# A change to a kernel

A Trainium2 kernel in raw Bass. Each change is traced through the code before it is run; then its result is given, and at the end why.

## The inputs

From the reference program:

~~~python
D_MODEL = 1024
BATCH = 1
SEQ = 512
DEPTH = 1
CTX_LEN = 256
GRID_W = 64
NORM_EPS = 1e-6
RW_HEAD = 64
RW_HEADS = D_MODEL // RW_HEAD
RW_DIM = RW_HEADS * RW_HEAD
RW_DECAY_LORA = 64
RW_AAA_LORA = 64
RW_GATE_LORA = 128
RW_GN_EPS = 64e-5
RW_COLS = 3 * RW_DIM + 2 * RW_DECAY_LORA + 2 * RW_AAA_LORA + RW_GATE_LORA
RW_SPLITS = (RW_DIM, 2 * RW_DIM, 3 * RW_DIM, 3 * RW_DIM + 2 * RW_DECAY_LORA, 3 * RW_DIM + 2 * RW_DECAY_LORA + 2 * RW_AAA_LORA)
SSM_DIM = 2 * D_MODEL
SSM_HEAD = 64
SSM_HEADS = SSM_DIM // SSM_HEAD
SSM_GROUPS = 4
SSM_HPG = SSM_HEADS // SSM_GROUPS
SSM_STATE = 128
SSM_CONV = 5
SSM_CHUNK = 128
SSM_BC = SSM_GROUPS * SSM_STATE
SSM_CONV_DIM = SSM_DIM + 2 * SSM_BC
SSM_COLS = SSM_DIM + SSM_CONV_DIM + 2 * SSM_HEADS
GATE_COLS = 2 * D_MODEL
N_IN = RW_COLS + SSM_COLS + GATE_COLS
IN_SPLITS = (RW_COLS, RW_COLS + SSM_COLS)
N_EXPERTS = 16
EXPERT_FF = 1024
EC_CAPACITY = 2
F32 = jnp.float32
RET_HEADS = 4
RET_DK = 128
GDN_HEADS = 4
GDN_DK = 128
def setup_inputs(seed=0):
    out = dict(first_inputs(seed))
    for name, value in second_inputs(seed + 1).items():
        if name != "x":
            out[name + "_2"] = value
    return out
def setup_inputs(seed=0):
    import zlib
    import numpy as np
    out = dict(_drawn_inputs(seed))
    spreads = {}
    factors = {'norm2_post': 7.26,
     'rw_w2': 2.853,
     'rw_a0': 2.948,
     'rw_ln_w': 5.894,
     'rw_ln_b': 4.918,
     'ssm_conv_b': 2.711,
     'ssm_d': 4.277,
     'ssm_norm': 3.924,
     'mod_b_2': 3.171,
     'norm_mix_w_2': 6.648,
     'gdn_a_log_2': 3.306,
     'gdn_norm_w_2': 8.0,
     'norm_ffn_w_2': 4.952,
     'b_group_2': 7.866,
     'b_router_2': 27.464}
    for name, (base, spread) in spreads.items():
        noise = np.random.default_rng([zlib.crc32(name.encode()), seed]).standard_normal(out[name].shape)
        drawn = base * np.exp(spread * noise) if base else spread * noise
        out[name] = jnp.asarray(drawn.astype(out[name].dtype))
    for name, factor in factors.items():
        out[name] = (out[name] * factor).astype(out[name].dtype)
    return out
~~~

## The kernel

This version passes the check below. Parts that the changes do not touch are left out, as marked.

~~~python
from contextlib import ExitStack, contextmanager
import numpy as np
import concourse.bass as bass
from concourse import mybir
F32 = mybir.dt.float32
U32 = mybir.dt.uint32
ALU = mybir.AluOpType
ACT = mybir.ActivationFunctionType
AX = mybir.AxisListType
P = 128
D = 1024
KC = D // P
SEQ, CTX = 512, 256
NT = CTX + SEQ
# ... lines 15 to 19 left out
RW_NCH = NT // RW_C
RW_CC = CTX // RW_C
# ... lines 22 to 49 left out
def constants():
    i = np.arange(P)
    row, col = i[:, None], i[None, :]
    same = row // RW_C == col // RW_C
# ... lines 54 to 62 left out
    parts["chunk_start"] = np.broadcast_to((np.arange(NT) % RW_C != 0) * 1.0, (P, NT))
# ... lines 64 to 68 left out
    at, where = 0, {}
# ... lines 70 to 73 left out
def level_masks():
    i = np.arange(P)
    row, col = i[:, None], i[None, :]
# ... lines 77 to 82 left out
    where = {name: (P * n, P * n + P) for n, name in enumerate(parts)}
# ... lines 84 to 90 left out
def shift(dve, link, ps, bank, dst, mu0, mu1, rest, with_ctx):
    streams = [(dst[:, CTX:NT], ps[:, bank, :], SEQ)] if with_ctx else [(dst, ps[:, bank, :], SEQ)]
    if with_ctx:
        streams.append((dst[:, 0:CTX], ps[:, bank + 1, 0:CTX], CTX))
# ... lines 95 to 98 left out
def opening(nc, consts, cs, a, hT, xw, xa, xg, ahead):
    NTT, NB, NM = NT // P, 4, 2
    cst = lambda name: consts[:, WHERE[name][0]:WHERE[name][1]]
    tile = lambda t: slice(P * t, P * t + P)
    halves = lambda k: ((slice(CTX, NT), 0), (slice(0, CTX), 1))
    with ExitStack() as keep:
# ... lines 105 to 107 left out
        bias, g = sb("op_bias", [P, 2 * KC]), sb("op_g", [P, KC])
# ... lines 109 to 112 left out
        mus, rest, pre = sb("op_mu", [P, 3, 2]), sb("op_rest", [P, 3]), sb("op_pre", [P, 2, NT])
        ps = keep.enter_context(nc.psum_tensor("op_ps", [P, 8, 512], F32, allow_name_mangling=True))
        tbank = lambda t, h: 2 * (t % 2) + h
        with stage(nc) as (s, block, _):
# ... lines 117 to 119 left out
            def _(sp):
                sp.dma_start(craw[:, :, :], a["cvec"]).then_inc(s.c_in, 16)
                sp.dma_start(consts[:, :], a["consts"]).then_inc(s.consts_in, 16)
                for j in range(NB):
                    if j == NB - 1:
                        sp.dma_start(bias[:, :], a["ada_cols"]).then_inc(s.cols_in, 16)
                        sp.dma_start(g[:, :], a["norm1_pre"]).then_inc(s.cols_in, 16)
                    sp.dma_start(modw[:, j, :, :], a["ada"][j]).then_inc(slab_in[j], 16)
                    for t in range(2 * j, min(2 * j + 2, NTT)):
                        src = a["ctx"][tile(t), :] if t < CTX // P else a["x"][tile(t - CTX // P), :]
                        sp.dma_start(x[:, t, :], src).then_inc(x_in[t], 16)
# ... lines 131 to 135 left out
            def _(pe):
# ... lines 137 to 157 left out
                def lora(b):
# ... lines 159 to 165 left out
                    for k in range(KC):
                        if b == 0:
                            pe.wait_ge((s.scaled_by_dve, s.scaled_by_act)[k % 2], k // 2 + 1)
                        pe.matmul(ps[:, bank, :], w[:, k, tile(b)], hT[:, k, CTX:NT], start=k == 0, stop=k == KC - 1)
                    for k in range(KC):
                        mm = pe.matmul(ps[:, bank + 1, 0:CTX], w[:, k, tile(b)], hT[:, k, 0:CTX], start=k == 0, stop=k == KC - 1)
# ... lines 172 to 184 left out
            def _(act):
# ... lines 186 to 208 left out
                for k in range(1, KC, 2):
# ... lines 210 to 213 left out
                    for cols, m in halves(k):
                        ins = act.activation(hT[:, k, cols], hT[:, k, cols], ACT.Identity, bias=mods[:, k, m:m + 1], scale=a1[:, k, m:m + 1])
                    ins.then_inc(s.scaled_by_act, 1)
                act.wait_ge(s.shifted, 1)
                act.activation(xw, pre[:, 0, :], ACT.Tanh).then_inc(s.activated, 1)
                act.wait_ge(s.shifted, 3)
                act.activation(xg, pre[:, 1, :], ACT.Sigmoid)
            @block.vector
            def _(dve):
# ... lines 223 to 257 left out
                link(dve.tensor_tensor(mods[:, :, :], ps[:, 4, 0:2 * KC * NM].rearrange("p (k m) -> p k m", m=NM), free_copies(bias[:, :], NM), ALU.add))
# ... lines 259 to 269 left out
                for b in range(3):
# ... lines 271 to 273 left out
                    dst = xa if b == 1 else pre[:, b // 2, :]
                    shift(dve, link, ps, 2 * (b % 2), dst, mus[:, b, 0:1], mus[:, b, 1:2], rest[:, b:b + 1], True)
                    dve.sem_inc(s.shifted, 1)
def rwkv(nc, cst, hT, xw, xa, xg, w, slabs, lora, pars, ya_dram, mods):
# ... lines 278 to 280 left out
    MU, W0, A0, KK, KA, RK, LNW, LNB = 0, 6, 8, 10, 11, 12, 13, 14
# ... lines 282 to 285 left out
    rows = lambda h: slice(64 * h, 64 * h + 64)
# ... lines 287 to 293 left out
    with ExitStack() as keep:
        sb = lambda name, shape: keep.enter_context(nc.sbuf_tensor(name, shape, F32))
        lws = sb("rw_lw", [P, 2, 2, P])
# ... lines 297 to 300 left out
        kc, vc, rc = sb("rw_k", [P, NT]), sb("rw_v", [P, NT]), sb("rw_r", [P, SEQ])
        kk, qq, ee, e1 = (sb(f"rw_{n}", [P, NT]) for n in ("kk", "q", "e", "e1"))
        sgs, aas = sb("rw_sg", [P, 2, NT]), sb("rw_a", [P, 2, NT])
# ... lines 304 to 320 left out
        t1 = tk[:, 12:16, :, 192:256].rearrange("p u h n -> p (u h) n")
        t2 = tk[:, 0:4, :, 192:256].rearrange("p u h n -> p (u h) n")
        cond = sb("rw_cond", [P, KC, 32])
        mw = sb("rw_mod_w", [P, SLOTS, 4 * MW])
        mrow = sb("rw_mod_row", [P, MW])
        ps = keep.enter_context(nc.psum_tensor("rw_ps", [P, 8, 512], F32))
# ... lines 327 to 333 stand in the diff
        product_bank = lambda q: 4 if q else NEAR[0]
        halved = lambda a: a.rearrange("p (d u) n -> p d u n", d=2)
        mod_stores = [(0, 0, 2, 0, 320, 0), (1, 0, 2, 0, 192, 320), (1, 2, 3, 192, 320, 512), (2, 2, 3, 0, 320, 640), (3, 2, 3, 0, 320, 960)]
        NMOD = 16 * len(mod_stores)
        def mod_parts(c):
            for g, r0, r1, lo, hi, at in mod_stores:
                m, first = (mod_a, (c + 4) * 512 + at) if at < 512 else (mod_b, c * 768 + at - 512)
                yield mrow[32 * g + r0:32 * g + r1, lo:hi], m[1][:, first:first + hi - lo].broadcast_to([r1 - r0, hi - lo]), m[2][0:r1 - r0, first:first + hi - lo]
        with stage(nc) as (s, block, _):
# ... lines 343 to 347 left out
            def _(sp):
                def next_pair(p):
# ... lines 350 to 352 left out
                    sp.dma_start(lws[:, p % 2, :, :], lora[p, :, 0:2, :]).then_inc(lora_in[p % 2], 16)
# ... lines 354 to 361 left out
                def mod_bias(c):
# ... lines 363 to 366 left out
                    for row, bias, _ in mod_parts(c):
                        sp.dma_start(row, bias).then_inc(s.mod_bias, 16)
# ... lines 369 to 406 left out
                    pool.memset(xb[:, :, :].rearrange("p i c -> p (i c)")[:, 0:1024:33], -1.0).then_inc(s.xb_set, 1)
            @block.tensor
            def _(pe):
                where = {(1, 0): ps[:, 0, :], (1, 1): ps[:, 3, 0:256], (2, 0): ps[:, 1, :], (2, 1): ps[:, 3, 256:512], (0, 0): ps[:, 2, :]}
                def project_part(j, part, k0, k1):
                    for k in range(k0, k1):
                        tokens = hT[:, k, CTX:NT] if part == 0 else hT[:, k, 0:CTX]
# ... lines 414 to 424 stand in the diff
                        mm = pe.matmul(ps[:, 0, 2 * t:2 * t + 2], e1[:, P * t:P * t + P], halves[:, 0:P:64], start=True, stop=True)
                    mm.then_inc(s.kk_summed, 1)
                def kk_spread(p):
                    pe.wait_ge(s.norm_wide, p + 1)
                    for t in range(6):
                        out = ps[:, 3, P * t:P * t + P] if t < 2 else ps[:, 0, P * (t - 2):P * (t - 2) + P]
                        mm = pe.transpose(out, kk[:, P * t:P * t + P], ident)
# ... lines 432 to 440 left out
                def near(c, d):
                    pe.wait_ge(s.filled, 2 * c + d + 1)
                    left, right = (kr, bk) if d else (bk, kr)
                    for u in range(RW_NCH * d, RW_NCH * d + RW_NCH):
                        for h in range(2):
                            mm = pe.matmul(ps[rows(h), NEAR[u // 8], cols(u % 8)], left[rows(h), u, 0:64], right[rows(h), u, 0:64], start=True, stop=True)
                        if u % 8 == 7:
                            mm.then_inc(s.near_done, 1)
                def turn_y(c):
                    pe.wait_ge(s.normed, c + 1)
                    for x in range(8):
                        for h in range(2):
                            r = rows(h)
                            mm = pe.matmul(ps[r, YT, cols(x)], t1[r, x, :], ident[r, r], start=True, stop=True)
                    mm.then_inc(s.y_turned, 1)
                def turn_v(c):
                    if c:
                        pe.wait_ge(state_ready[0], 10 * c)
                    for x in range(RW_NCH):
                        for h in range(2):
                            mm = pe.matmul(ps[rows(h), 6 + x // 8, cols(x % 8)], vc[rows(h), cols(x)], fold[rows(h), :], start=True, stop=True)
                    mm.then_inc(s.v_turned, 1)
                def keys(c, q):
# ... lines 464 to 470 left out
                    for x in range(4):
                        for h in range(2):
                            u = 4 * q + x
                            mm = pe.matmul(ps[rows(h), product_bank(q), P * x:P * x + n], bk[rows(h), u, 64:P], kr[rows(h), u, 0:n], start=True, stop=True)
                    mm.then_inc(s.products, 1)
                    if not is_ctx(q):
                        for x in range(4):
                            for h in range(2):
                                u = 4 * q + x
                                mm = pe.matmul(ps[rows(h), 5, cols(x)], bk[rows(h), u, 0:64], kr[rows(h), u, 64:P], start=True, stop=True)
# ... lines 481 to 485 left out
                    for side in range(2):
                        for x in range(4):
                            for h in range(2):
                                pe.matmul(ps[rows(h), 6, cols(2 * x + side)], bk[rows(h), 4 * q + x, cols(side)], fold[rows(h), :], start=True, stop=True)
                    for x in range(4):
                        for h in range(2):
                            mm = pe.matmul(ps[rows(h), 7, cols(4 * (q % 2) + x)], kr[rows(h), 4 * q + x, 0:64], fold[rows(h), :], start=True, stop=True)
                    mm.then_inc(s.tokens, 1)
                def value_part(c):
                    pe.wait_ge(s.masked, 10 * c + 10)
                    pe.wait_ge(s.tokens_kept, 6 * c + 6)
                    for g in range(3):
                        for u in range(8 * g, 8 * g + 8):
                            for h in range(2):
                                mm = pe.matmul(ps[rows(h), 4 + g, cols(u % 8)], tk[rows(h), u, 1, 0:64], tk[rows(h), u, 1, 64:P], start=True, stop=True)
# ... lines 501 to 522 left out
                def wu(c, q):
                    if q >= 2:
                        pe.wait_ge(s.wu_kept, 6 * c + q - 1)
                    for x in range(4):
                        for h in range(2):
                            u = 4 * q + x
                            mm = pe.matmul(ps[rows(h), 4 + q % 2, P * x:P * x + P], xt[rows(h), u, :], kx[rows(h), u, :], start=True, stop=True)
                    mm.then_inc(s.wu_done, 1)
                def mr(c, q):
# ... lines 532 to 535 left out
                    for x in range(4):
                        u = 4 * q + x
                        for h in range(2):
                            mm = pe.matmul(ps[rows(h), 6 + q % 2, P * x:P * x + n], tk[rows(h), u, 0, 0:64], tk[rows(h), u, 0, P:P + n], start=True, stop=True)
                    mm.then_inc(s.mr_done, 1)
                def new_part(c):
                    for g in range(3):
                        if g == 2:
                            pe.wait_ge(s.mr_kept, 6 * c + 5)
                        for u in range(8 * g, 8 * g + 8):
                            for side in range(2):
                                for h in range(2):
                                    mm = pe.matmul(ps[rows(h), 4 + g, cols(u % 8)], tk[rows(h), u, side, P:192], tk[rows(h), u, side, 64:P], start=side == 0, stop=side == 1)
                        mm.then_inc(s.n_done, 1)
                def scan_step(c, step):
                    for d in range(2):
# ... lines 552 to 554 left out
                        if step + 1 < RW_NCH:
                            for h in range(2):
                                mm = pe.matmul(ps[rows(h), SCAN[d], 0:64], tk[rows(h), u, 0, 0:64], state(d, step)[rows(h), :], start=True, stop=True)
                            mm.then_inc(scan_done[d], 1)
                        if step <= 8:
                            v = RW_NCH * d + step - 1 + RW_CC
                            for side in range(2):
                                for h in range(2):
                                    pe.matmul(ps[rows(h), Y, cols(step - 1)], tk[rows(h), v, side, 192:256], tk[rows(h), v, side, 64:P],
                                              start=step == 1 and d == 0 and side == 0, stop=False, skip_group_check=True)
                        if step >= RW_CC:
                            end = step == RW_NCH - 1 and d == 1
                            for h in range(2):
                                mm = pe.matmul(ps[rows(h), Y, cols(order[d][step] - RW_CC)], tk[rows(h), u, 1, 0:64], state(d, step)[rows(h), :],
# ... lines 569 to 571 left out
                for c in range(-1, PAIRS):
# ... lines 573 to 584 left out
                    if prep:
# ... lines 586 to 594 left out
                        lora_products(p, 0)
                    if core:
                        keys(c, 1)
                    if prep:
                        project_part(1, 0, 3, 6)
                        pe.wait_ge(s.gates, 4 * p + 2)
                        lora_products(p, 1)
                    if core:
                        keys(c, 2)
                    if prep:
                        project_part(1, 0, 6, 8)
                        pe.wait_ge(s.gates, 4 * p + 4)
# ... lines 607 to 655 left out
                    if core:
# ... lines 657 to 659 left out
                        pe.matmul(ps[:, GATE, :], gw[:, :], xg[:, CTX:NT], start=True, stop=True).then_inc(s.gate_done, 1)
                    if prep:
                        pe.wait_ge(s.kk_done, p + 1)
                    for step in range(1, RW_NCH):
                        if core:
                            scan_step(c, step)
                        if prep and step <= 4:
                            project_part(2, 1, 2 * step - 2, 2 * step)
                turn_y(LAST)
# ... lines 669 to 680 stand in the diff
                def factors(p, d):
                    act.wait_ge(s.exponents, 2 * p + d + 1)
                    if d == 0:
                        act.wait_ge(s.kk_summed, p + 1)
                        act.activation(e1[:, :], qq[:, :], ACT.Exp, scale=-KAPPA).then_inc(s.first_exp, 1)
                    else:
                        act.activation(e1[:, :], ee[:, :], ACT.Exp, scale=KAPPA).then_inc(s.first_exp, 1)
# ... lines 688 to 710 left out
                for c in range(-1, PAIRS):
                    core, p = c >= 0, c + 1
                    prep = p < PAIRS
                    par = pars2[:, p % 2, :]
                    if core:
# ... lines 716 to 718 left out
                        turned = chunks(ps[:, 6:8, :].rearrange("p b n -> p (b n)")[:, 0:NT])
# ... lines 720 to 728 left out
                    if prep:
                        act.wait_ge(par_in[p % 2], 16 * (p // 2) + 16)
                        act.wait_ge(s.rest_ready, p + 1)
                        gates(p, 0)
                    if core:
                        keep_tokens(c, 1)
                    if prep:
                        gates(p, 1)
# ... lines 737 to 739 left out
                    if prep:
                        centre(p, 1, 0, kc[:, CTX:NT], ps[:, 0, :])
                        centre(p, 1, 1, kc[:, 0:CTX], ps[:, 3, 0:256])
# ... lines 743 to 757 left out
                    if prep:
                        act.wait_ge(s.shifted_k, p + 1)
                        act.activation(e1[:, :], kc[:, :], ACT.Square, scale=par[:, KK:KK + 1]).then_inc(s.kk_squared, 1)
# ... lines 761 to 784 left out
                    if prep:
                        factors(p, 1)
                        act.activation(half[:, :, :], half[:, :, :], ACT.Exp, scale=-KAPPA).then_inc(s.halved, 1)
                        centre(p, 2, 0, vc[:, CTX:NT], ps[:, 1, :])
                        centre(p, 2, 1, vc[:, 0:CTX], ps[:, 3, 256:512])
                deviation(LAST)
            @block.vector
            def _(dve):
# ... lines 793 to 820 left out
                            mask(c, j // 5)
                    dve.transpose(by_row[:, :, :].rearrange("p u c -> p c u"), xb[:, :, :].rearrange("p i c -> p c i")).then_inc(s.turned, 1)
                    dve.transpose(by_col[:, :, :].rearrange("p u i -> p i u"), xb[:, :, :]).then_inc(s.turned, 1)
                def neighbours(p, j, part, dst, u, n):
                    dve.wait_ge(s.named(f"centred{j}{part}"), p + 1)
                    par = pars2[:, p % 2, :]
# ... lines 827 to 833 stand in the diff
                    link(dve.tensor_scalar(half[:, d, :], q3[:, :, RW_C - 1], 0.5, None, ALU.mult))
                    link(dve.tensor_tensor(q3, q3, free_copies(half[:, d, :], RW_C), ALU.subtract))
# ... lines 836 to 842 stand in the diff
                    link(dve.scalar_tensor_tensor(aa, aa, 1.0, kc[:, :], ALU.add, ALU.mult))
                    if d == 0:
                        dve.tensor_copy(ksum[:, :], aa[:, CTX:NT]).then_inc(s.ksum_started, 1)
                    else:
                        dve.wait_ge(s.ksum_started, p + 1)
                        link(dve.tensor_tensor(ksum[:, :], ksum[:, :], aa[:, CTX:NT], ALU.add))
                def fill(p, d):
# ... lines 850 to 854 left out
                    dve.tensor_tensor(bk[:, u, 0:64], token_cut(sgs[:, d, :]), token_cut(bf[:, :]), ALU.mult)
                    dve.tensor_tensor(bk[:, u, 64:P], token_cut(aas[:, d, :]), token_cut(bf[:, :]), ALU.mult)
# ... lines 857 to 870 left out
                for c in range(-1, PAIRS):
                    core, p = c >= 0, c + 1
                    prep = p < PAIRS
                    par = pars2[:, p % 2, :]
                    if prep:
                        dve.wait_ge(par_in[p % 2], 16 * (p // 2) + 16)
                        link(dve.tensor_tensor(rest[:, :], par[:, 0:6:2], par[:, 1:6:2], ALU.add))
                        dve.tensor_scalar(rest[:, :], rest[:, :], -1.0, 1.0, ALU.mult, ALU.add).then_inc(s.rest_ready, 1)
                    if core:
                        dve.wait_ge(s.bonus_done, c + 1)
                        dve.tensor_tensor(t2, chunks(ps[:, 3, :]), chunks(vc[:, CTX:NT]), ALU.mult).then_inc(s.bonus_kept, 1)
                        substitute(c)
                    if prep:
                        neighbours(p, 1, 0, kc[:, CTX:NT], ps[:, 0, :], SEQ)
                        neighbours(p, 1, 1, kc[:, 0:CTX], ps[:, 3, 0:256], CTX)
# ... lines 886 to 902 left out
                    if prep:
# ... lines 904 to 906 left out
                        dve.scalar_tensor_tensor(kk[:, CTX:NT], kc[:, CTX:NT], par[:, KK:KK + 1], ps[:, 0, :], ALU.mult, ALU.mult)
                        dve.scalar_tensor_tensor(kk[:, 0:CTX], kc[:, 0:CTX], par[:, KK:KK + 1], ps[:, 3, 0:256], ALU.mult, ALU.mult).then_inc(s.kk_done, 1)
# ... lines 909 to 933 left out
                    if prep:
                        neighbours(p, 2, 0, vc[:, CTX:NT], ps[:, 1, :], SEQ)
# ... lines 936 to 938 left out
                    if prep:
                        neighbours(p, 2, 1, vc[:, 0:CTX], ps[:, 3, 256:512], CTX)
# ... lines 941 to 957 left out
                    if prep:
# ... lines 959 to 965 left out
                        dve.scalar_tensor_tensor(ksum[:, :], ksum[:, :], par[:, RK:RK + 1], rc[:, :], ALU.mult, ALU.mult).then_inc(s.prepared, 1)
# ... lines 967 to 979 left out
SSM_H, SSM_G, SSM_C = 32, 4, 128
HPG = SSM_H // SSM_G
NCH = NT // SSM_C
CCH = CTX // SSM_C
GW = HPG * 64
# ... lines 985 to 1004 left out
def ssm_branch(nc, cst, hT, hTp, dt_slab, dt_bias, a_log, tok, ssq, blocks, z_slabs, pars, dcoef, gains, yb_dram, cum_dram, w, wz, gate_slabs):
# ... lines 1006 to 1008 left out
    A, B, T, ST, YI, IN = (0, 1), 2, 3, (4, 5), 6, 7
# ... lines 1010 to 1013 left out
    with ExitStack() as keep:
        sb = lambda name, shape: keep.enter_context(nc.sbuf_tensor(name, shape, F32))
        par = sb("sg_par", [P, SSM_G, 36])
        dco = sb("sg_dco", [P, SSM_G * HPG])
        gain = sb("sg_gain", [P, SSM_G, 4])
        acc = sb("sg_acc", [P, 2, NT])
        xc = sb("sg_xc", [P, 2, NT])
# ... lines 1021 to 1026 left out
        xw = sb("sg_xw", [P, 2, GW])
# ... lines 1028 to 1035 left out
        ps = keep.enter_context(nc.psum_tensor("sg_ps", [P, 8, 512], F32))
        DT, CUM, ACROSS = 4, (5, 6), (7, 4)
        wdt = zs[:, 0, :].rearrange("p (k n) -> p k n", k=KC)
        bias, alog = zs[:, 1, 0:64], zs[:, 1, 64:128]
# ... lines 1040 to 1043 left out
        with stage(nc) as (s, block, _):
# ... lines 1045 to 1049 left out
            def _(sp):
# ... lines 1051 to 1066 left out
                sp.dma_start(bias, dt_bias.broadcast_to([P, 64])).then_inc(s.rows_in, 16)
# ... lines 1068 to 1070 left out
                sp.dma_start(par[:, :, :], pars.rearrange("g p b n -> p g (b n)")).then_inc(s.par_in, 16)
# ... lines 1072 to 1104 left out
            def _(pool):
                for k in range(KC):
                    rows = hT[:, k, CTX:NT].rearrange("p (r w) -> p w r", w=64)
                    pool.tensor_copy(hTp[:, k, :].rearrange("p (w r) -> p w r", w=64), rows).then_inc(s.permuted, 1)
                pool.memset(ssq[:, :], 0.0).then_inc(s.ssq_zero, 1)
            @block.tensor
            def _(pe):
# ... lines 1112 to 1137 left out
                def context(p, j):
# ... lines 1139 to 1141 left out
                    for k in range(KC):
                        mm = pe.matmul(ps[:, B, 0:CTX], w[:, j, k, :], hT[:, k, 0:CTX], start=k == 0, stop=k == KC - 1)
                    mm.then_inc(s.ctx_done, 1)
                def turn(p, j, part):
                    at = 11 * p
                    if j == 1:
                        pe.wait_ge(s.silu, 6 * p + 2)
                        pe.wait_ge(s.turn_kept, 10 * p + 2)
                        for c in range(nl):
                            mm = pe.matmul(ps[:, T, P * c:P * c + P], bt[:, CTX + P * c:CTX + P * c + P], ct[:, p % 2, P * c:P * c + P], start=True, stop=True)
                        mm.then_inc(s.turned, 1)
                        return
                    src = bt if j == 0 else xc[:, j % 2, :]
# ... lines 1155 to 1160 left out
                    for i, c in enumerate(range(CCH, NCH) if part == 0 else range(CCH)):
                        mm = pe.transpose(ps[:, T, P * i:P * i + P], src[:, P * c:P * c + P], cst("ident"))
# ... lines 1163 to 1173 left out
                def recur(c, n):
# ... lines 1175 to 1185 left out
                    if step + 1 < NCH:
# ... lines 1187 to 1189 left out
                        pe.matmul(ps[:, ST[d], :], btok[:, c % 2, ch, :], xw[:, n % 2, :], start=True, stop=True).then_inc(st_done[d], 1)
# ... lines 1191 to 1240 left out
            def _(act):
                def decay(m):
                    g, (c, d, q) = m // 16, item(m % 16)
                    act.wait_ge(cum_in[m % RING], 16 * (m // RING) + 16)
                    for h in range(4):
                        here = kern[:, m % RING, P * h:P * h + P]
                        own = rates(g, 2, d, c + CCH)[:, 4 * q + h:4 * q + h + 1]
                        act.activation(here, here, ACT.Relu, bias=own, scale=-1.0).then_inc(s.clamped, 1)
                    act.wait_ge(s.clamped, 4 * m + 4)
                    act.activation(kern[:, m % RING, :], kern[:, m % RING, :], ACT.Exp, scale=-1.0).then_inc(s.decayed, 1)
                def silu(p, j):
                    b = ORDER[j]
                    act.wait_ge(s.convolved, 6 * p + j + 1)
                    bias = par[:, p, 6 * b + 5:6 * b + 6]
# ... lines 1255 to 1262 left out
                    if b == 5:
                        act.activation(ct[:, p % 2, :], acc[:, j % 2, CTX:NT], ACT.Silu, bias=bias).then_inc(s.silu, 1)
                    else:
                        dst = bt if b == 4 else xc[:, j % 2, :]
                        act.activation(dst, acc[:, j % 2, :], ACT.Silu, bias=bias).then_inc(s.silu, 1)
                def keep_turn(p, j, part):
# ... lines 1269 to 1271 left out
                    src = ps[:, T, 0:P * count].rearrange("p (c n) -> p c n", n=P)
                    if j == 0:
                        act.copy(btok[:, p % 2, chunks, :], src).then_inc(s.turn_kept, 1)
                    else:
                        act.copy(x[:, p % 2, chunks, P * (j - 2):P * (j - 2) + P], src).then_inc(s.turn_kept, 1)
# ... lines 1277 to 1282 left out
                def keep_rows(c, chunk):
# ... lines 1284 to 1290 left out
                    for b in range(4):
                        dst = ybt[:, b, :].rearrange("p (r w) -> p w r", w=64)[:, 16 * chunk:16 * chunk + 16, :]
                        src = ps[:, bank, P * b:P * b + P].rearrange("p (w r) -> p w r", r=8)
                        ins = act.activation(dst, src, ACT.Copy, scale=gain[:, c, b:b + 1])
# ... lines 1295 to 1335 left out
            def _(dve):
                link = linker(dve, s.dve_link)
                def taps(p, j, out, src, n):
                    b = ORDER[j]
                    tap = lambda i: par[:, p, 6 * b + i:6 * b + i + 1]
                    link(dve.tensor_scalar(out, src, tap(2), None, ALU.mult))
                    for i in (0, 1, 3, 4):
                        lo, hi = max(0, 2 - i), min(n, n + 2 - i)
                        link(dve.scalar_tensor_tensor(out[:, lo:hi], src[:, lo + i - 2:hi + i - 2], tap(i), out[:, lo:hi], ALU.mult, ALU.add))
                def conv_latent(p, j):
# ... lines 1346 to 1349 left out
                    taps(p, j, acc[:, j % 2, CTX:NT], ps[:, A[j % 2], :], SEQ)
# ... lines 1351 to 1353 left out
                def conv_context(p, j):
                    dve.wait_ge(s.ctx_done, 5 * p + j - (j > 1) + 1)
                    taps(p, j, acc[:, j % 2, 0:CTX], ps[:, B, 0:CTX], CTX)
# ... lines 1357 to 1364 left out
                def weigh_state(c, n):
                    step, d = n // 2, n % 2
                    ch = steps[d][step]
                    dve.tensor_tensor(by_head(xw[:, n % 2, :]), by_head(x[:, c % 2, ch, :]), free_copies(rates(c, 5, d, ch), 64), ALU.mult).then_inc(s.xw_ready, 1)
# ... lines 1369 to 1403 left out
                def step_sizes():
                    dve.wait_ge(s.rows_in, 32)
                    dve.wait_ge(s.dt_product, 2)
                    link(dve.tensor_tensor(dt_x, ps[:, DT, 0:64 * NCH].rearrange("p (c h) -> p c h", h=64), per_unit(bias, NCH), ALU.add))
# ... lines 1408 to 1476 left out
def merge(nc, hT, ya_dram, yb_dram, ssq, ssq_dram, gates, proj_a, proj_b, m, ga, gb):
    NTT = SEQ // P
    with ExitStack() as keep:
# ... lines 1480 to 1483 left out
        ps = keep.enter_context(nc.psum_tensor("mg_ps", [P, 8, 512], F32))
        with stage(nc) as (s, block, _):
# ... lines 1486 to 1488 left out
            def _(sp):
# ... lines 1490 to 1495 left out
                rows = ssq_dram.rearrange("(w t r) -> r w t", t=4, r=2)
                for r in range(2):
                    sp.dma_start(rstd[64 * r:64 * r + 64, :], rows[r], allow_slow_non_contiguous=True).then_inc(s.ssq_in, 16)
                for j, (dst, src) in enumerate(((ga, gates[1]), (gb[:, :, :], gates[3]), (pa[:, :, :], proj_a[1]), (pb[:, :, :], proj_b[1]))):
                    sp.wait_ge(done[j], NTT)
                    sp.dma_start(dst, src).then_inc(landed[j], 16)
            @block.tensor
            def _(pe):
                def product(n, j):
                    half, t = n // NTT, n % NTT
                    w, src, nk, off = ((ga, hT, KC, CTX), (gb, hT, KC, CTX), (pa, yaT, KC, 0), (pb, ybT, 2 * KC, 0))[j]
# ... lines 1507 to 1515 left out
                    for k in range(nk):
                        mm = pe.matmul(ps[:, 4 * (n % 2) + j, :], src[:, k, off + P * t:off + P * t + P], w[:, k, :], start=k == 0, stop=k == nk - 1)
# ... lines 1518 to 1525 left out
            def _(act):
                act.wait_ge(s.mean, 1)
                act.activation(rstd[:, :], rstd[:, :], ACT.Sqrt).then_inc(s.root, 1)
                for n in range(2 * NTT):
                    if n >= 2:
                        act.wait_ge(s.merged, n - 1)
                    for j in range(2):
                        act.wait_ge(done[j], n + 1)
                        act.activation(gate[:, n % 2, j, :], ps[:, 4 * (n % 2) + j, :], ACT.Sigmoid).then_inc(s.gates, 1)
            @block.vector
            def _(dve):
# ... lines 1537 to 1541 left out
                for n in range(2 * NTT):
# ... lines 1543 to 1545 left out
                    dve.wait_ge(s.gates, 2 * n + 2)
# ... lines 1547 to 1551 left out
def settle(nc, cst, source, rows, norm, x_in, x_out, cols, head, lg, xT=None, xn_dram=None, xn_keep=None, ahead=()):
    NTT, H, KB = SEQ // P, 2, 8
    STEPS = ((0, 0), (1, 0), (0, 1), (1, 1), (2, 0), (2, 1), (3, 0), (3, 1))
    step_of = {th: n for n, th in enumerate(STEPS)}
    m, slabs, left, right = source
    gate_row, norm_row = rows
# ... lines 1558 to 1560 left out
    with ExitStack() as keep:
        sb = lambda name, shape: keep.enter_context(nc.sbuf_tensor(name, shape, F32, allow_name_mangling=True))
        if m is not None:
            mT, w = sb("se_mT", [P, KB, SEQ]), sb("se_w", [P, H, KB, 512])
            left, right = mT, lambda k, h: w[:, h, k, :]
# ... lines 1566 to 1568 left out
        gate, row = sb("se_gate", [P, D]), sb("se_row", [P, D])
# ... lines 1570 to 1574 left out
        ps = keep.enter_context(nc.psum_tensor("se_ps", [P, 8, 512], F32, allow_name_mangling=True))
# ... lines 1576 to 1578 left out
        with stage(nc) as (s, block, _):
            w_in, xn_stored = [s.w_in0, s.w_in1], [s.xn_stored0, s.xn_stored1]
            @block.sync
            def _(sp):
# ... lines 1583 to 1594 left out
                for dst, src, landed in ahead:
                    sp.dma_start(dst, src).then_inc(landed, 16)
# ... lines 1597 to 1607 left out
            def _(pe):
                def product(n, ks):
# ... lines 1610 to 1616 left out
                    for k in ks:
                        mm = pe.matmul(ps[:, ybank(t, h), :], left[:, k, tile(t)], right(k, h), start=k == 0, stop=k == KB - 1)
# ... lines 1619 to 1663 left out
            def _(act):
# ... lines 1665 to 1684 left out
                def keep_xT(t):
                    act.wait_ge(s.turned, H * t + 1)
                    for k in range(4):
                        ins = act.activation(xT[:, k, tile(t)], ps[:, 4, tile(k)], ACT.Identity, bias=sh[:, k:k + 1], scale=a[:, k:k + 1])
# ... lines 1689 to 1715 left out
            def _(dve):
                link = linker(dve, s.dve_link)
                def mean(dst, ss, t, squared, done):
                    for h in range(H):
                        dve.wait_ge(squared, done[h])
                        if h == 0:
                            link(dve.tensor_scalar(dst[:, t:t + 1], ss[:, t, 0:1], 1.0 / D, EPS, ALU.mult, ALU.add))
                    return dve.scalar_tensor_tensor(dst[:, t:t + 1], ss[:, t, 1:2], 1.0 / D, dst[:, t:t + 1], ALU.mult, ALU.add)
# ... lines 1724 to 1803 left out
def choice_experts(nc, cst, lg, positions, idx, scat, xn_dram, a_col, sh_col, ring, spare, early, w_slabs, ye):
# ... lines 1805 to 1809 left out
    with ExitStack() as keep:
# ... lines 1811 to 1813 left out
        at = sb("ct_at", [NE, CAP], U32)
# ... lines 1815 to 1822 left out
        ps = keep.enter_context(nc.psum_tensor("ex_ps", [P, 8, 512], F32, allow_name_mangling=True))
        with stage(nc, early.all) as (s, block, _):
# ... lines 1825 to 1839 left out
            def _(sp):
# ... lines 1841 to 1846 left out
                for g in range(FIRST, TOTAL):
                    dst, landed, _ = home(g)
                    for half in range(2):
                        ks = slice(4 * half, 4 * half + 4)
                        sp.wait_ge(s.used, part_used(before(g), half))
                        sp.dma_start(dst[:, ks, :], w_slabs[g][:, ks, :]).then_inc(landed, 16)
# ... lines 1853 to 1860 left out
            def _(pe):
# ... lines 1862 to 1866 left out
                def both_experts(g, src, bank):
# ... lines 1868 to 1870 left out
                    for k in range(KC):
                        for j in range(2):
                            mm = pe.matmul(ps[halves[j], bank, :], src[:, k, halves[j]], home(g + j)[0][:, k, :], start=k == 0, stop=k == KC - 1)
# ... lines 1874 to 1962 left out
HEADS = 4
# ... lines 1964 to 1967 left out
def gdn_decays(nc, cst, lg, dt_bias, a_log, tok, w_ahead, first_slabs, tables):
    H = HEADS
    with ExitStack() as keep:
        sb = lambda name, shape: keep.enter_context(nc.sbuf_tensor(name, shape, F32, allow_name_mangling=True))
        bias = sb("gd_bias", [P, H])
        alog = sb("gd_alog", [P, H])
        x, u, v, z = (sb(n, [P, CH2, H]) for n in ("gd_x", "gd_u", "gd_v", "gd_z"))
        ps = keep.enter_context(nc.psum_tensor("gd_ps", [P, 2, 512], F32, allow_name_mangling=True))
        with stage(nc) as (s, block, _):
            @block.sync
            def _(sp):
                sp.dma_start(bias[:, :], dt_bias.broadcast_to([P, H])).then_inc(s.rows_in, 16)
# ... lines 1980 to 1982 left out
                for table, src in tables:
                    sp.dma_start(table, src).then_inc(s.tables_in, 16)
# ... lines 1985 to 1987 left out
            def _(pe):
                pe.wait_ge(s.scaled, 1)
                for n, a in enumerate((0, 7)):
# ... lines 1991 to 1995 left out
            def _(act):
                act.activation(tok[:, 5, :, :], lg[:, :, H:2 * H], ACT.Sigmoid)
# ... lines 1998 to 2003 left out
            def _(dve):
                link = linker(dve, s.dve_link)
                dve.wait_ge(s.rows_in, 32)
                link(dve.tensor_tensor(x[:, :, :], lg[:, :, 0:H], per_unit(bias[:, :], CH2), ALU.add))
# ... lines 2008 to 2026 left out
def mixer_heads(nc, cst, xmT, tok, slabs, taps, decay, rope, norm_w, m, w, blank):
# ... lines 2028 to 2030 left out
    at = lambda h, a, c: tok[:, a, c, h:h + 1]
    per_chunk = lambda a: a.rearrange("p (c i) -> p c i", i=P)
    units = lambda a: a[:, 0:2 * P].rearrange("p (u i) -> p u i", i=P)
    TURN_BANK = (0, 1, 2, 3, 0)
    PAIR_BANK = (3, 0)
    with ExitStack() as keep:
        sb = lambda name, shape: keep.enter_context(nc.sbuf_tensor(name, shape, F32))
        par = sb("mh_par", [P, HEADS, 16])
# ... lines 2039 to 2057 left out
        nothing = sb("mh_nothing", [P, D])
        ps = keep.enter_context(nc.psum_tensor("mh_ps", [P, 8, 512], F32))
        with stage(nc) as (s, block, _):
# ... lines 2061 to 2064 left out
            def _(sp):
                sp.dma_start(par[:, :, :], taps.rearrange("h p b n -> p h (b n)")).then_inc(s.par_in, 16)
# ... lines 2067 to 2085 left out
            def _(pe):
# ... lines 2087 to 2121 left out
                def turn(h, n):
# ... lines 2123 to 2128 left out
                    for c in range(CH2):
                        src = (kn, kb, qn)[n][:, c, :] if n < 3 else qkr[:, c, P * (n - 3):P * (n - 3) + P]
                        mm = pe.transpose(ps[:, TURN_BANK[n], P * c:P * c + P], src, ident)
# ... lines 2132 to 2233 left out
            def _(act):
# ... lines 2235 to 2252 left out
                def gates(h, n):
                    t, dst = n % 4, (gate_r, gate_g)[n // 4 - 1]
                    i = 8 * h + n - 4
                    act.wait_ge(s.token_major, 12 * h + n + 1)
                    act.activation(dst[:, t, :], ps[:, 4 + t, 0:256], ACT.Silu)
                    if i >= 2:
                        act.wait_ge(s.gated, i - 1)
                    act.activation(sg[:, n % 2, :], ps[:, 4 + t, 256:512], ACT.Sigmoid).then_inc(s.token_kept, 1)
                def keep_turn(h, n):
                    dst = (turned[:, 0, :], kq[:, :, 0:P], kq[:, :, P:2 * P], turned[:, 1, :], turned[:, 2, :])[n]
                    act.wait_ge(s.turns, 5 * h + n + 1)
                    src = ps[:, TURN_BANK[n], :]
                    act.copy(dst, per_chunk(src) if n in (1, 2) else src).then_inc(s.turns_kept, 1)
# ... lines 2266 to 2284 left out
                for h in range(HEADS):
# ... lines 2286 to 2294 left out
                    gates(h, 4)
                    keep_turn(h, 3)
                    keep_turn(h, 4)
                    gates(h, 5)
                    act.wait_ge(s.diff_ready, h + 1)
                    act.activation(dm[:, :, :], dm[:, :, :], ACT.Exp).then_inc(s.decay_ready, 1)
                    for n in range(6, 10):
                        gates(h, n)
                    retain_square(h, 0)
                    retain_square(h, 1)
                    gates(h, 10)
# ... lines 2306 to 2309 left out
                    gates(h, 11)
# ... lines 2311 to 2328 left out
            def _(dve):
# ... lines 2330 to 2332 left out
                def tap(h, b, i):
                    one = lambda j: par[:, h, 4 * b + j:4 * b + j + 1]
                    out, src = acc[:, b % 2, :], ps[:, 5 + b % 2, :]
                    if i == 0:
# ... lines 2337 to 2339 left out
                        link(dve.tensor_scalar(out, src, one(3), None, ALU.mult))
                    else:
                        d = 4 - i
                        link(dve.scalar_tensor_tensor(out[:, d:SEQ], src[:, 0:SEQ - d], one(i - 1), out[:, d:SEQ], ALU.mult, ALU.add))
# ... lines 2344 to 2363 left out
                def gate(h, n):
                    t, dst = n % 4, (gate_r, gate_g)[n // 4 - 1]
                    dve.wait_ge(s.token_kept, 12 * h + n + 1)
                    dve.tensor_tensor(dst[:, t, :], dst[:, t, :], sg[:, n % 2, :], ALU.mult).then_inc(s.gated, 1)
# ... lines 2368 to 2497 left out
def route(nc, cst, raw, bias, weight, slot, npass, ahead):
    NTT, G, E = SEQ // P, 4, 4
    MORE = -(-SEQ // SLOTS) - 1
    with ExitStack() as keep:
# ... lines 2502 to 2514 left out
        ps = keep.enter_context(nc.psum_tensor("rt_ps", [P, 2, 512], F32, allow_name_mangling=True))
        with stage(nc) as (s, block, _):
            @block.sync
            def _(sp):
                for dst, src in ahead:
                    sp.dma_start(dst, src).then_inc(s.ahead_in, 16)
# ... lines 2521 to 2534 left out
            def _(dve):
                link = linker(dve, s.dve_link)
                link(dve.tensor_tensor(lg[:, :, :], raw, per_unit(bias, NTT), ALU.add))
# ... lines 2538 to 2573 left out
                for j, h in enumerate((h1, h2)):
                    for dst, a in ((weight[:, :, j], comb[:, :, :]), (slot[:, 0, :, j], counts), (slot[:, 1, :, j], per_unit(cst("base"), NTT))):
                        link(dve.tensor_tensor(pick[:, :, :], flat(h), a, ALU.mult))
                        link(dve.tensor_reduce(dst, pick[:, :, :], AX.X, ALU.add))
# ... lines 2578 to 2583 left out
def grouped_experts(nc, cst, slot, weight, npass, cols, xn, drams, w_slabs, ring, gates, x, ss):
# ... lines 2585 to 2587 left out
    gate, gate_q = gates
    ident = cst("ident")
    tile = lambda t: slice(P * t, P * t + P)
    both = [slice(64 * b, 64 * b + 64) for b in range(2)]
# ... lines 2592 to 2595 left out
    U, UQ, T, XT, Y = (0, 1), (2, 7), 3, 4, 6
    turns_before = lambda i, q: i + q
    count = nc.values_load(npass[0:1, 0:1], min_val=1, max_val=6)
    with ExitStack() as keep:
# ... lines 2600 to 2602 left out
        row, low, high = (sb(n, [P, NTT, 2]) for n in ("ge_row", "ge_low", "ge_high"))
# ... lines 2604 to 2609 left out
        ps = keep.enter_context(nc.psum_tensor("ge_ps", [P, 8, 512], F32, allow_name_mangling=True))
        with nc.Fori(0, count):
            with stage(nc) as (s, block, _):
# ... lines 2613 to 2767 left out
                def _(dve):
                    link = linker(dve, s.dve_link)
                    def keep_turned(dst):
                        for k in range(KC):
                            ins = dve.tensor_scalar(dst[:, k, :], ps[:, XT + k // 4, tile(k % 4)], a[:, k:k + 1], sh[:, k:k + 1], ALU.mult, ALU.add)
# ... lines 2773 to 2829 left out
def lay_out(i):
# ... lines 2831 to 2871 left out
    out["gates"] = halves(w[:, RW_COLS + 5184:])
# ... lines 2873 to 2894 left out
    RQ, RK, RV, RG, GQ, GK, GV, GZ, GA, SA, SB = 0, 512, 1024, 2048, 3072, 3584, 4096, 5120, 6144, 6152, 7176
# ... lines 2896 to 2922 left out
def program(nc, a, out):
    with ExitStack() as keep:
# ... lines 2925 to 2940 left out
        with ExitStack() as mixer:
            hT = mixer.enter_context(nc.sbuf_tensor("hT", [P, KC, NT], F32, allow_name_mangling=True))
            with ExitStack() as rw:
              xw, xa, xg = (rw.enter_context(nc.sbuf_tensor(n, [P, NT], F32)) for n in ("xw", "xa", "xg"))
              w = rw.enter_context(nc.sbuf_tensor("rw_w", [P, KC, 3 * P], F32))
              opening(nc, consts, cs[:, :, :], a, hT, xw[:, :], xa[:, :], xg[:, :], (w, a["rw_slabs"][0]))
              rwkv(nc, cst, hT, xw, xa, xg, w, a["rw_slabs"], a["rw_lora"], a["rw_pars"], ya_dram,
                   (cs, (a["ada"], a["ada_b"], mod1), (a["mod2_w"], a["mod2_b"], mod2)))
            w, wz = (mixer.enter_context(nc.sbuf_tensor(n, shape, F32)) for n, shape in (("sg_w", [P, 6, KC, P]), ("sg_wz", [P, KC, GW])))
            with ExitStack() as ssm:
# ... lines 2951 to 2953 left out
                ssm_branch(nc, cst, hT, hTp, a["dt_slab"], a["dt_bias"], a["a_log"], tok, ssq, a["xbc_blocks"], a["z_slabs"], a["conv_pars"],
                           a["ssm_d"], a["ssm_gain"], yb_dram, cum_dram, w, wz, a["gates"])
# ... lines 2956 to 3021 left out
~~~

## The check

Each version is built for the chip and then run in the instruction-level simulator with its race detector on. The run must end, and the outputs must be finite and agree with the reference within bounds. A version can fail by a data race, a semaphore race, a deadlock, NaN or inf, wrong values, a read of memory that it has not written, or a refusal by the build. The simulator fills memory that was never written with NaN and refuses most reads of bytes that still belong to an earlier tile.

## Change 1, to the kernel above

~~~diff
--- before.py
+++ after.py
@@ -327,7 +327,7 @@
         facs = fac[:, :, :].rearrange("p d c -> p (d c)")
         state = lambda d, step: kx[:, unit(d, 0), 0:64] if step == 1 else kx[:, unit(d, step), 64:P]
         token_cut = lambda a, lo=0: a.rearrange("p (c t) -> p c t", t=RW_C)[:, lo:, :]
-        XW, XA, XC = 1, 2, 3
+        XS, XC = (1, 2), 3
         SCAN, Y, MOD, GATE, YT = (7, 0), 4, 1, 5, 4
         PRODUCTS = (0, 1, 3, 5, 6, 8, 10)
         NEAR = (2, 1, 0)
@@ -414,11 +414,13 @@
                         mm = pe.matmul(where[j, part], w[:, k, P * j:P * j + P], tokens, start=k == 0, stop=k == KC - 1)
                     if k1 == KC:
                         mm.then_inc(s.named(f"projected{j}{part}"), 1)
-                def lora_products(p, d):
-                    for j, src in enumerate((xw, xa)):
-                        pe.matmul(ps[:, (XW, XA)[j], :], lws[rows(d), p % 2, j, :], src[rows(d), CTX:NT], start=True, stop=True)
-                        mm = pe.matmul(ps[:, XC, CTX * j:CTX * j + CTX], lws[rows(d), p % 2, j, :], src[rows(d), 0:CTX], start=True, stop=True)
-                    mm.then_inc(s.lora_done, 1)
+                def lora_products(p, j):
+                    src = (xw, xa)[j]
+                    left = [lws[rows(d), p % 2, j, :] for d in range(2)]
+                    pe.matmul(ps[:, XS[0], :], left[0], src[rows(0), CTX:NT], start=True, stop=True)
+                    pe.matmul(ps[:, XC, CTX:2 * CTX], left[1], src[rows(1), 0:CTX], start=True, stop=True)
+                    pe.matmul(ps[:, XS[1], :], left[1], src[rows(1), CTX:NT], start=True, stop=True)
+                    pe.matmul(ps[:, XC, 0:CTX], left[0], src[rows(0), 0:CTX], start=True, stop=True).then_inc(s.lora_done, 1)
                 def kk_sums(p):
                     pe.wait_ge(s.kk_squared, p + 1)
                     for t in range(6):
@@ -669,12 +671,13 @@
             @block.scalar
             def _(act):
                 act.wait_ge(s.cleared, 3)
-                def gates(p, d):
-                    act.wait_ge(s.lora_done, 2 * p + d + 1)
+                def gates(p, j):
+                    act.wait_ge(s.lora_done, 2 * p + j + 1)
                     par = pars2[:, p % 2, :]
-                    for j, (dst, bias) in enumerate(((sgs, W0 + d), (aas, A0 + d))):
-                        act.activation(dst[:, d, CTX:NT], ps[:, (XW, XA)[j], :], ACT.Sigmoid, bias=par[:, bias:bias + 1])
-                        act.activation(dst[:, d, 0:CTX], ps[:, XC, CTX * j:CTX * j + CTX], ACT.Sigmoid, bias=par[:, bias:bias + 1]).then_inc(s.gates, 1)
+                    for d in range(2):
+                        dst, bias = (sgs, W0 + d) if j == 0 else (aas, A0 + d)
+                        act.activation(dst[:, d, CTX:NT], ps[:, XS[d], :], ACT.Sigmoid, bias=par[:, bias:bias + 1])
+                        act.activation(dst[:, d, 0:CTX], ps[:, XC, CTX * d:CTX * d + CTX], ACT.Sigmoid, bias=par[:, bias:bias + 1]).then_inc(s.gates, 1)
                 def centre(p, j, part, dst, src):
                     act.wait_ge(s.named(f"projected{j}{part}"), p + 1)
                     act.activation(dst, src, ACT.Copy, scale=rest[:, j:j + 1]).then_inc(s.named(f"centred{j}{part}"), 1)
@@ -827,7 +830,7 @@
                     link(dve.scalar_tensor_tensor(dst[:, 1:n], u[:, 0:n - 1], par[:, 2 * j:2 * j + 1], dst[:, 1:n], ALU.mult, ALU.add))
                     link(dve.scalar_tensor_tensor(dst[:, 0:n - 1], u[:, 1:n], par[:, 2 * j + 1:2 * j + 2], dst[:, 0:n - 1], ALU.mult, ALU.add))
                 def exponents(p, d):
-                    dve.wait_ge(s.gates, 4 * p + 2 * d + 1)
+                    dve.wait_ge(s.gates, 4 * p + d + 1)
                     sg = sgs[:, d, :]
                     link(dve.tensor_tensor_scan(qq[:, :], cst("chunk_start"), sg, 0.0, ALU.mult, ALU.add))
                     q3 = qq[:, :].rearrange("p (c t) -> p c t", t=RW_C)
@@ -836,7 +839,7 @@
                     dve.tensor_tensor(ee[:, :], qq[:, :], sg, ALU.subtract).then_inc(s.exponents, 1)
                 def write_keys(p, d):
                     dve.wait_ge(s.exponents, 2 * p + d + 1)
-                    dve.wait_ge(s.gates, 4 * p + 2 * d + 2)
+                    dve.wait_ge(s.gates, 4 * p + d + 3)
                     sg, aa, ka = sgs[:, d, :], aas[:, d, :], pars2[:, p % 2, KA:KA + 1]
                     link(dve.tensor_tensor(sg, kk[:, :], aa, ALU.mult))
                     link(dve.tensor_scalar(aa, aa, -1.0, ka, ALU.add, ALU.mult))
~~~

### Trace

1. The hunks in order.
   - Constants: `XW, XA, XC = 1, 2, 3` becomes `XS, XC = (1, 2), 3`. Banks 1, 2 and 3 stay.
   - `lora_products(p, j)`: one call now serves one source (xw or xa) for both directions, with four matmuls into banks 1, 3, 2, 3 and one increment of `lora_done`.
   - `gates(p, j)`: reads banks 1, 2, 3 and writes both directions of `sgs` (j=0) or `aas` (j=1), with two increments of `gates`.
   - `exponents`: the wait goes from `4p+2d+1` to `4p+d+1`.
   - `write_keys`: the wait goes from `4p+2d+2` to `4p+d+3`.

2. Names. `XS` is a tuple, indexed as `XS[0]`, `XS[1]` and `XS[d]`. The shown users of `XW` and `XA` are all rewritten. Any use in left-out lines cannot be judged. The lower-case `xw` and `xa` are the arguments of `rwkv` and are untouched.

3. Values and shapes. Left[0] is `lws[0:64, p%2, j, :]` and left[1] is `lws[64:128, p%2, j, :]`, both K=64, M=128. The moving sides are `src[rows(d), 256:768]`, 512 columns, and `src[rows(d), 0:256]`. Stationary and moving operands start on the same partition, 0 or 64. Results: bank 1 holds d=0 latent, bank 2 holds d=1 latent, bank 3 columns 0:256 hold d=0 context and 256:512 hold d=1 context. The readers take `ps[:, XS[d], :]` and `ps[:, XC, CTX*d:CTX*d+CTX]`, which agree for d=0 and d=1. Biases are parameter columns 6 and 7 for `sgs`, 8 and 9 for `aas`, as before. Every product lands where its sigmoid reads it.

4. Flags in bank 3. Does the fourth matmul's `start=True` spoil the columns 256:512 left by the second? The Trainium skill's PSUM page says that such a start clears written bits over the bank and not data. No later matmul accumulates on the second one, so its values stand. All four groups are single matmuls with stop=True.

5. Row tiles. The old call used only rows(d), so all four of its matmuls sat in one row tile. Now matmuls 1 and 4 use rows 0:64, and matmuls 2 and 3 use rows 64:128. The PSUM page says that two TensorE writes from different row tiles into one bank and quadrant at the same time collide. Candidates are taken by pair.
   - Matmul 1 (bank 1) with matmul 2 (bank 3): different banks.
   - Matmul 1 (bank 1) with matmul 3 (bank 2): different banks.
   - Matmul 3 (bank 2) with matmul 4 (bank 3): different banks.
   - Matmul 2 with matmul 4: both bank 3, all four quadrants, different row tiles. This is the only dangerous pair.

6. Can matmuls 2 and 4 overlap? Matmul 2 streams 256 columns in rows 64:128 while matmul 1 streams 512 in rows 0:64. Matmul 3 needs the tile that matmul 2 occupies, so it streams after it. The TensorE page says that matmuls start and end in program order, so matmul 4 cannot start before matmul 3 starts. Matmul 4 also shares rows 0:64 with matmul 1, which streams twice as many columns as matmul 2. In column units matmul 2 spans about 0 to 256, and matmul 4 begins near 512. The chip's schedule therefore keeps them apart by roughly 256 columns, although no semaphore stands between them. A detector that demanded a wait for any such pair would object; nothing printed settles that, and it remains the largest risk.

7. Neighbours on the PE queue. After `lora_products(p, 0)` come `keys(c, 1)`, whose printed writes go to banks 4, 5, 6 and 7 for q=1, and `project_part(1, 0, 3, 6)`, which writes bank 0 with K=128. Neither touches bank 3. `lora_products(p, 1)` follows `pe.wait_ge(s.gates, 4 * p + 2)`. After it `keys(c, 2)` again avoids bank 3, and a wait for `4p+4` follows `project_part(1, 0, 6, 8)`. The lines ahead of the first call are left out, but both versions write the same three banks from the first call.

8. Semaphore `lora_done`. Pair 0: the calls give 1 and 2, and `gates` waits for 1 and 2. Pair 3 waits for 7 and 8. The last pair follows the same form. The increment rides on matmul 4, and since matmuls end in program order, the other three have ended with it.

9. Semaphore `gates` and PSUM reuse. Pair 0: `sgs` d=0 gives 1, `sgs` d=1 gives 2, `aas` d=0 gives 3, `aas` d=1 gives 4. The PE wait for 2 precedes the second overwrite. The last read, bank 3 columns 256:512, carries that increment, and the earlier reads of banks 1, 2 and 3 precede it on ScalarE, a strict FIFO. The same holds at 4. Banks are not overwritten early.

10. Consumer waits. `exponents(0, 0)` waits for 1 and reads `sgs[:, 0]`; `exponents(0, 1)` waits for 2 and reads `sgs[:, 1]`. `write_keys(0, 0)` waits for 3 and reads `aas[:, 0]`; `write_keys(0, 1)` waits for 4 and reads `aas[:, 1]`. For p=3 the values are 13, 14, 15 and 16. Both parts of each direction, latent and context, precede the carrying increment. Exact.

11. Earlier overwrite of `sgs[:, 1]`. It is now written in `gates(p, 0)`, before the second product. Its last reader of the preceding pair is `fill(p-1, 1)` on VectorE. `gates(p, 0)` is preceded by `act.wait_ge(s.rest_ready, p + 1)`, and that increment is issued at the top of VectorE's next iteration, behind all of the earlier iteration's VectorE work. VectorE is a strict FIFO. `near(c, d)` also waits for `filled` 2c+2 for direction 1. No printed line uses `sgs[:, 1]` as scratch between the two `gates` calls.

12. Deadlock. Could the stronger wait of `write_keys(p, 0)`, 4p+3 in place of 4p+2, close a cycle? It follows `exponents` and needs `kk`. `kk_done` needs `centre(p, 1, 0)`, which stands after `gates(p, 1)` in ScalarE's order, so `gates` is already 4p+4 by then. `exponents(p, 1)` now waits for less. No cycle forms.

13. Weight reuse. Each pair still reads all of `lws[:, p%2]` over two calls, and two increments close it. The load's own wait is left out; a wait for the pair's second increment covers both layouts.

14. Weighing. Values, counts and bank reuse close. The riskiest new access is matmul 4's write of bank 3 from the other row tile than matmul 2. The interposed `pe.matmul(ps[:, XS[1], :], left[1], ...)` in matmul 2's own tile, with in-order starts, separates them. The forecast is a pass, with a bank conflict report as the leading alternative.

Verdict before the run: it passes the check (chance of passing: 79 in 100).

### Result

The version failed with a data race.

~~~text
PsumBankConflict: PSUM bank conflict (core 0): PE WRITE(rw_ps) and the earlier PE WRITE(rw_ps) both use PSUM bank 3, partitions 0-31, and nothing orders them: the earlier instruction is PE instruction #149 and engine PE is only synchronized with PE instructions through #144. PSUM collision: two Tensor Engine matmuls from different row tiles (stationary operands at SBUF partitions 64 and 0, tiling mode 64x128) write the same PSUM bank quadrant (partitions 0-127 and 0-127) without ordering. The PE array runs different row tiles of one tiling mode concurrently; on trn2 this is NRT error 1004 (PSUM_COLLISION) at 4 or more fp32 columns per matmul and silently wrong sums at 1-2 columns.
Prior Instruction I-994 :  PE Matmult out=[dt.float32@rw_ps_set+1792:[[4096, 128], [1, 256]]] in=[dt.float32@xw_set+49152:[[768, 64], [1, 256]], dt.float32@rw_lw_set+32768:[[512, 64], [1, 128]]] start_tensor_calc=True stop_tensor_calc=True tile_size=(64, 128) tile_position=(64, 0) 
Current Instruction I-996 :  PE Matmult out=[dt.float32@rw_ps_set+1536:[[4096, 128], [1, 256]]] in=[dt.float32@xw_set:[[768, 64], [1, 256]], dt.float32@rw_lw_set:[[512, 64], [1, 128]]] start_tensor_calc=True stop_tensor_calc=True tile_size=(64, 128) tile_position=(0, 0)  update:S[lora_done_997]++1
~~~

## Why change 1 failed

Another version passed the same check. Against the failing version:

~~~diff
--- before.py
+++ after.py
@@ -418,8 +418,9 @@
                     src = (xw, xa)[j]
                     left = [lws[rows(d), p % 2, j, :] for d in range(2)]
                     pe.matmul(ps[:, XS[0], :], left[0], src[rows(0), CTX:NT], start=True, stop=True)
-                    pe.matmul(ps[:, XC, CTX:2 * CTX], left[1], src[rows(1), 0:CTX], start=True, stop=True)
+                    pe.matmul(ps[:, XC, CTX:2 * CTX], left[1], src[rows(1), 0:CTX], start=True, stop=True).then_inc(s.lora_half, 1)
                     pe.matmul(ps[:, XS[1], :], left[1], src[rows(1), CTX:NT], start=True, stop=True)
+                    pe.wait_ge(s.lora_half, 2 * p + j + 1)
                     pe.matmul(ps[:, XC, 0:CTX], left[0], src[rows(0), 0:CTX], start=True, stop=True).then_inc(s.lora_done, 1)
                 def kk_sums(p):
                     pe.wait_ge(s.kk_squared, p + 1)
~~~

`lora_products(p, j)` now mixes both partition halves in one call. Its second matmul, `pe.matmul(ps[:, XC, CTX:2 * CTX], left[1], src[rows(1), 0:CTX], ...)`, has its stationary operand at partition 64. Its fourth, `ps[:, XC, 0:CTX], left[0]`, has it at partition 0. Both write bank 3 on all 128 partitions, in disjoint columns. The message names them as I-994 (`tile_position=(64, 0)`, offset 1792 = 3·512 + 256) and I-996 (`(0, 0)`, offset 1536 = 3·512). No wait stands between them: PE was synchronized only through #144, and the earlier write is #149.

The deciding rule is in the message and in the Trainium skill's PSUM page: matmuls of different row tiles may not write one bank and quadrant at once, and software must order them. The matmul to bank 2 between them is not a wait.

The repair puts `.then_inc(s.lora_half, 1)` on the second matmul and `pe.wait_ge(s.lora_half, 2 * p + j + 1)` before the fourth. The increment fires on completion, so the pair is truly ordered: a cure.

On a chip such an overlap gives error 1004 at this width. Whether these two overlap, with a 512-column matmul of the second's own row tile issued between, is not run and no page settles it.

The trace in hindsight. Step 6 went wrong. Step 5 had isolated the exact pair and the rule, but step 6 let it go on "keeps them apart by roughly 256 columns, although no semaphore stands between them". That is a timing estimate, and the PSUM page asks software to ensure synchronization. The four printed lines hold no `wait_ge` and no increment before `lora_done`, which was enough to forecast the conflict. Step 6 even said that a detector demanding a wait would object, then claimed nothing printed settled it, and step 14 ranked the pass first.

The in-order start and end of matmuls supports the semaphore argument of step 8; it does not forbid two row tiles from running together.

Step 5 also said that the old call kept to one row tile without drawing the consequence: with only `rows(d)` per call, and the second call behind `pe.wait_ge(s.gates, 4 * p + 2)`, bank 3 never met two row tiles unordered.

The counts in steps 9 and 10 stand; the passing version keeps those waits.

To carry over. When a regrouping puts matmuls of one tiling mode with stationary operands at partitions 0 and 64 into one batch, list every PSUM bank and quadrant both write and look for a wait or an explicit drain between them; disjoint columns or an interposed matmul do not count as order.
